# A change to a kernel

A Trainium2 kernel in raw Bass. Each change is traced through the code before it is run; then its result is given, and at the end why.

## The inputs

From the reference program:

~~~python
D_MODEL = 1024
BATCH = 1
SEQ = 256
DEPTH = 2
HEAD_DIM = 64
MIX_WIDTH = D_MODEL
MOBA_HEADS = 6
MLSTM_HEADS = 4
SWA_Q_HEADS = 6
SWA_KV_HEADS = 2
MOBA_WIDTH = MOBA_HEADS * HEAD_DIM
MLSTM_WIDTH = MLSTM_HEADS * HEAD_DIM
SWA_Q_WIDTH = SWA_Q_HEADS * HEAD_DIM
SWA_KV_WIDTH = SWA_KV_HEADS * HEAD_DIM
MOBA_BLOCK = 256
MOBA_TOPK = 3
MOBA_Q_CHUNK = 64
MLSTM_CHUNK = 64
CONV_WIDTH = 4
SWA_WINDOW = 128
ROPE_THETA = 10000.0
D_FF = 4 * D_MODEL
NORM_EPS = 1e-6
IN_SPLITS = (MOBA_WIDTH, MOBA_WIDTH, MOBA_WIDTH, SWA_Q_WIDTH, SWA_KV_WIDTH, SWA_KV_WIDTH, 2 * MLSTM_WIDTH, MLSTM_WIDTH, MLSTM_WIDTH, MLSTM_HEADS, MLSTM_HEADS)
IN_WIDTH = sum(IN_SPLITS)
GRID_W = 64
CTX_LEN = 256
N_Q_HEADS = 8
N_KV_HEADS = 2
GQA_GROUP = N_Q_HEADS // N_KV_HEADS
ATTN_WIDTH = N_Q_HEADS * HEAD_DIM
KV_WIDTH = N_KV_HEADS * HEAD_DIM
CONV_GROUPS = 4
CONV_WIDTH_2 = CONV_GROUPS * 64
CONV_K = 3
FOURIER_GROUPS = 4
FOURIER_GROUP_DIM = 64
N_BRANCHES = 3
D_FF_2 = 4 * D_MODEL
Q_BLOCK = 128
def setup_inputs(seed=0):
    out = dict(first_inputs(seed))
    for name, value in second_inputs(seed + 1).items():
        if name != "x":
            out[name + "_2"] = value
    return out
def setup_inputs(seed=0):
    import zlib
    import numpy as np
    out = dict(_drawn_inputs(seed))
    spreads = {}
    factors = {'conv_b': 4.109,
     'igate_b': 41.654,
     'mlstm_norm': 4.577,
     'moba_q_norm': 8.0,
     'moba_k_norm': 8.0,
     'swa_q_norm': 8.0,
     'swa_k_norm': 8.0,
     'swa_sinks': 3.645,
     'ctx_2': 8.0,
     'c_ctx_2': 3.045,
     'b_mod_2': 4.688,
     'g_norm1_2': 4.441,
     'g_norm2_2': 3.526,
     'g_q_2': 8.0,
     'g_k_2': 8.0}
    for name, (base, spread) in spreads.items():
        noise = np.random.default_rng([zlib.crc32(name.encode()), seed]).standard_normal(out[name].shape)
        drawn = base * np.exp(spread * noise) if base else spread * noise
        out[name] = __import__('jax').numpy.asarray(drawn.astype(out[name].dtype))
    for name, factor in factors.items():
        out[name] = (out[name] * factor).astype(out[name].dtype)
    return out
~~~

## The kernel

This version passes the check below. Parts that the changes do not touch are left out, as marked.

~~~python
from contextlib import ExitStack
from itertools import islice
import numpy as np
import concourse.bass as bass
from concourse import mybir
F32 = mybir.dt.float32
F32R = mybir.dt.float32r
ALU = mybir.AluOpType
ACT = mybir.ActivationFunctionType
AX_X = mybir.AxisListType.X
P = 128
D = 1024
KT = D // P
S = 256
NT = S // P
DEPTH = 2
DH = 64
# ... lines 18 to 20 left out
MOBA_H, ML_H, SWA_H, SWA_KV = 6, 4, 6, 2
C_MQ, C_MV, C_SQ, C_SV = 0, 2 * MOBA_H * DH, 3 * MOBA_H * DH, 3 * MOBA_H * DH + (SWA_H + SWA_KV) * DH
# ... lines 23 to 51 left out
M_SH, M_SC, M_GT = (0, 24), (8, 32), (16, 40)
# ... lines 53 to 56 left out
        self.c, self.here, self.step, self.n = c, groups > 0, step, 2 * groups
# ... lines 58 to 67 left out
        self.m_in = Slot(c, 2 * (l > 0))
# ... lines 69 to 78 left out
        self.p, self.layer, self.stream = p, (0, 0, 1)[p], (1, 0, 0)[p]
# ... lines 80 to 82 left out
        self.m_in = Slot(self.c, 2 * (p != 1))
        self.mod_bank = 2 if mini else 0
# ... lines 85 to 93 left out
        self.src = SRC1 * DEPTH + p + mini
# ... lines 95 to 111 left out
PASSES = []
# ... lines 113 to 115 left out
NO_SLOT = Slot(0, 0)
# ... lines 117 to 121 left out
        self.q, self.stream = q, 1 if mini else q.stream
        self.src, self.t, self.norm, self.pow = ((q.src - 1, q.t - 4, q.norm - 1, q.pow - 2) if mini else
                                                 (q.src, q.t, q.norm, q.pow))
# ... lines 125 to 127 left out
NORM_STEPS = [STEPS1 * l for l in range(DEPTH)]
K_ID, K_ONE, K_TRI = 0, 128, 256
K_M = 384
# ... lines 131 to 135 left out
def shape_constants():
# ... lines 137 to 141 left out
    low = np.float32(-1e30)
# ... lines 143 to 170 left out
def build(nc, a, out):
    with ExitStack() as ctx:
# ... lines 173 to 179 left out
        def sem(name):
            return ctx.enter_context(nc.semaphore(name))
# ... lines 182 to 185 left out
        X = sb("X", [P, NT, D])
        at_ah = at[0]
        AHL = sb("AHL", [P, KT, 2, S], F32R)
        AH, AL = AHL[:, :, 0, :], AHL[:, :, 1, :]
        at_yn = at[0]
        YN = sb("YN", [P, NT, D])
# ... lines 192 to 200 left out
        CT = sb("CT", [P, K_W])
        PAR = sb("PAR", [P, 256])
        MOD = sb("MOD", [P, DEPTH, 48, 2])
# ... lines 204 to 246 left out
        TMP = sb("TMP", [P, 2, 512], F32, at_pm)
# ... lines 248 to 261 left out
        TM = sb("TM", [P, 2, 512], F32, at_pt)
# ... lines 263 to 265 left out
        CTX = sb("CTX", [P, NT, D])
# ... lines 267 to 279 left out
        IDM = CT[:, K_ID:K_ID + P]
        ONES = CT[:, K_ONE:K_ONE + P]
        TRI = CT[:, K_TRI:K_TRI + P]
        PS = ctx.enter_context(nc.psum_tensor("PS", [P, 8, 512], F32))
# ... lines 284 to 292 left out
        s_gfree = sem("group_evacuated")
        s_ufree = sem("ubank_evacuated")
# ... lines 295 to 304 left out
        s_dv = sem("dve_chain")
# ... lines 306 to 319 left out
        s_src = sem("transpose_source")
        s_tp = sem("transposed")
        s_thi = sem("activation_high")
        s_tlo = sem("activation_low")
# ... lines 324 to 329 left out
        s_sm = sem("scores_masked")
        s_nb = sem("row_max")
        s_e = sem("exp_done")
        s_pt = sem("probs_transposed")
        s_pe = sem("probs_copied")
        s_o = sem("head_output")
        s_oe = sem("head_output_copied")
        s_ok = sem("first_heads_kept")
        s_oh = sem("head_output_high")
        s_ps = sem("probs_scaled")
        s_ht = sem("mlstm_h_turned")
        s_hth = sem("mlstm_h_high")
        s_htl = sem("mlstm_h_low")
        s_ske = sem("sink_in")
        s_sko = sem("sink_exp")
        s_cv = sem("conv_done")
        s_sg = sem("conv_sigmoid")
        s_lqk = sem("mlstm_qk")
        s_ga = sem("gate_abs")
        s_gl = sem("gate_log")
        s_lf = sem("log_forget")
        s_b = sem("cum_forget")
        s_dg = sem("diag_e")
        s_eb = sem("e_rows")
        s_me = sem("mlstm_exponent")
        s_mex = sem("mlstm_weights")
# ... lines 356 to 446 left out
        def chunks2(q):
# ... lines 448 to 450 left out
            yield from mod_chunks(q.m_in)
# ... lines 452 to 467 left out
            yield next(chunks)
            yield from mod_chunks(q.m_mlp)
            yield from chunks
        LP = PASSES[-1]
        NCH = LP.end
        def wide(i, j):
            return i > 0 or j > 1
        def copies(q, i, j):
            return 14 * q + 4 * i + j - 1
# ... lines 477 to 483 stand in the diff
            return norm_scale(e.q, 0, e.stream)
        def norm_scale(q, n, stream):
            return (lambda k: SCL[:, q.layer, n, k, stream:stream + 1],
                    lambda k: MOD[:, q.layer, M_SH[n] + k, stream:stream + 1])
        def pair_of(k):
            return 2 * (k - 11)
        def head_tile(v):
            return 2 * (v // 4) + v % 2, v % 4 // 2
        def probs(h):
            return PM[:, h % 2, 0:384] if h // 2 % 2 == 0 else PMB[:, h % 2, :]
        def turned_heads(pair):
            out = PS[:, 2, S * (pair % 2):S * (pair % 2) + S]
            return out, out if pair else YN[:, 1, 640:896], AH[:, pair, :], AL[:, pair, :]
        block = ctx.enter_context(nc.Block())
        @block.sync
        def _(sp):
            for t in range(NT):
                sp.dma_start(X[:, t, :], a["x"][0, P * t:P * t + P, :]).then_inc(s_xin[t], 16)
            def const(dst, src):
                sp.dma_start(dst, src).then_inc(s_cst, 16)
# ... lines 504 to 512 left out
            def load(c, src, kt, n):
# ... lines 514 to 516 left out
                sp.dma_start(dst, src).then_inc(s_raw[c % RAW_N], 16)
            n_row = [0]
            def rows(dst, src):
                sp.dma_start(dst, src.partition_broadcast(P)).then_inc(s_row, 16)
# ... lines 521 to 529 left out
            for l in range(DEPTH):
                for k, (src, kt, n) in enumerate(chunks1(l)):
# ... lines 532 to 538 left out
                    if c == LAYERS[-1].c_mlp:
                        sp.wait_ge(s_src, SRC1 * l + 3)
# ... lines 541 to 548 left out
        def _(pool):
# ... lines 550 to 564 left out
            pool.wait_ge(s_src, SRC1 * DEPTH - 1)
# ... lines 566 to 576 left out
        def _(act):
# ... lines 578 to 580 left out
            def link(ins):
                chain[0] += 1
                ins.then_inc(s_av, 1)
                act.wait_ge(s_av, chain[0])
            def const(dst, src):
                act.dma_start(dst, src).then_inc(s_cst, 16)
# ... lines 587 to 606 left out
            def sum_squares(src, free=None, m=NO_SLOT, junk=YN, tiles=range(NT)):
                for half in range(2):
                    if half:
                        spare(m, 0)
                    if free:
                        act.wait_ge(s_gfree, free - 1 + half)
                    cols = slice(512 * half, 512 * half + 512)
                    for t in tiles:
                        out = YN[:, t, cols] if junk is YN else junk[:, 2 * (NT * half + t):2 * (NT * half + t) + 2, :]
                        last = nc.scalar.activation(out, src[:, t, cols], ACT.Square, scale=D ** -0.5,
                                                    accum_out=SSQ[:, half, t:t + 1])
                last.then_inc(s_ss, 1)
            def high(n, scale=None, shift=None, steps=range(4)):
                for s in steps:
                    act.wait_ge(s_tp, n + s - steps[0] + 1)
                    dst = AH[:, 2 * s:2 * s + 2, :]
                    if scale is None:
# ... lines 624 to 629 stand in the diff
                                                    PS[:, norm_bank(n, s), 256 * j:256 * j + 256], ACT.Identity,
                                                    scale=scale(2 * s + j),
                                                    bias=0.0 if shift is None else shift(2 * s + j))
                    if whole:
                        last.then_inc(s_thi, 1)
                    else:
                        link(last)
                        cast(dst, out).then_inc(s_thi, 1)
            def copy_group(pair, c, dst, n):
                act.wait_ge(s_used, c + 1 + HL_N)
                for t in range(NT):
                    last = cast(dst[:, t, :], PS[:, 2 * pair + t, 0:n])
                last.then_inc(s_gfree, 1)
            def spare(m, j):
                if m.here:
                    ahead(m.at(j))
            def rows_out(m, bank, chunks=True):
                if m.here:
                    act.wait_ge(s_used, m.at(m.n - 1) + 1 + HL_N)
                    cast(ROWS[:, :], PS[:, bank, :]).then_inc(s_mrow, 1)
# ... lines 650 to 652 left out
            def mlp(q, c, u, late=NO_SLOT):
                e = EARLY.get(q)
                for i in range(4):
                    for j in range(8):
# ... lines 657 to 673 left out
                        if j < 4:
                            if wide(i, j):
                                act.wait_ge(s_ufree, u + 4 * i + j + 1 + 2)
# ... lines 677 to 686 left out
            for l in range(DEPTH):
                L = LAYERS[l]
                c0, g0, u0, t0, h0 = L.c_in, GR1 * l, UC1 * l, STEPS1 * l, 12 * l
# ... lines 690 to 698 left out
                else:
                    act.wait_ge(s_gfree, g0 + 1)
# ... lines 701 to 706 left out
                    act.wait_ge(s_gfree, g0 + 2)
# ... lines 708 to 724 left out
                for k in range(8):
# ... lines 726 to 729 left out
                    if k in (1, 2):
# ... lines 731 to 739 left out
                        last.then_inc(s_ufree, 1)
                    if k == 4:
                        copy_group(1, c0 + k, Z[:, :, 0:512], 512)
                        act.wait_ge(s_gfree, g0 + 4)
                        nc.scalar.activation(QK[:, :, 0:8, :].rearrange("p t h d -> p t (h d)"),
                                             Z[:, :, 0:512], ACT.Square).then_inc(s_sqa, 1)
                    if k == 5:
                        copy_group(0, c0 + k, Z[:, :, 512:768], 256)
                        act.wait_ge(s_gfree, g0 + 5)
                        nc.scalar.activation(QK[:, :, 8:12, :].rearrange("p t h d -> p t (h d)"),
                                             Z[:, :, 512:768], ACT.Square).then_inc(s_sq, 1)
                    if k == 6:
                        act.wait_ge(s_gfree, g0 + 3)
# ... lines 753 to 756 left out
                        nc.scalar.activation(GT2[:, :, :], GT2[:, :, :], ACT.Exp, scale=-1.0).then_inc(s_exm, 1)
# ... lines 758 to 786 left out
                def mlstm_high():
                    act.wait_ge(s_ht, l + 1)
                    cast(AH[:, 3, :], PS[:, 5, 0:S]).then_inc(s_hth, 1)
                def heads_out(pair):
                    act.wait_ge(s_o, 6 * l + pair + 1 + 1)
                    col = 2 * DH * pair if pair < MOBA_H // 2 else 2 * DH * pair + DH * ML_H
# ... lines 793 to 807 left out
                act.wait_ge(s_gfree, g0 + 7)
# ... lines 809 to 816 left out
                act.wait_ge(s_gfree, g0 + 8)
# ... lines 818 to 852 left out
            def keys_out(qk, j, ctx, bank):
                act.wait_ge(s_qt2, j + 1)
                cast(KTB[:, :, S * ctx:S * ctx + S],
                     PS[:, bank, :].rearrange("p (a n) -> p a n", a=2)).then_inc(s_qc2, 1)
            def gate_diagonals(q, n, dg):
                act.wait_ge(s_modc, 12 * q.layer + 6 * n + 6)
                for k in range(8):
                    last = nc.scalar.activation(dg[:, k, :], IDM, ACT.Identity,
                                                scale=MOD[:, q.layer, M_GT[n] + k, q.stream:q.stream + 1])
                last.then_inc(s_dgb, 1)
            def gate_rows(n, banks, factor):
                act.wait_ge(s_gt, n + 1)
                for j in range(2):
                    last = nc.scalar.activation(GTB[:, 512 * j:512 * j + 512], PS[:, banks[j], :], ACT.Identity,
                                                scale=factor)
# ... lines 868 to 873 left out
            def normed_high(q, t, scale, shift):
# ... lines 875 to 879 left out
                for b in range(2):
                    if b:
                        act.wait_ge(s_tv, 3 * q.p + 1)
                    cast(AH[:, 4 * b:4 * b + 4, 128 * t:128 * t + 128],
                         TMP[:, b, :].rearrange("p (a n) -> p a n", a=4)).then_inc(s_th, 1)
            def last_high(q, scale, shift):
                for g in range(4):
# ... lines 887 to 895 left out
                    cast(AH[:, 2 * g:2 * g + 2, 128:256], part).then_inc(s_th, 1)
# ... lines 897 to 903 left out
            for q in PASSES:
                c0, g0, R = q.c_in, q.g, CTX if q.stream else X
                n = 256 if q.stream else 512
                def pair(v0):
# ... lines 908 to 913 left out
                    for v in (v0, v0 + 1):
                        h, t = head_tile(v)
                        act.wait_ge(s_r2, q.att + v + 1)
                        nc.scalar.activation(PM[:, v % 2, 0:n], PM[:, v % 2, 0:n], ACT.Identity,
                                             scale=RN2[:, h, t:t + 1]).then_inc(s_e2, 1)
# ... lines 919 to 923 left out
                if q.mini:
# ... lines 925 to 928 left out
                    act.wait_ge(s_gfree, q.g + 2)
# ... lines 930 to 947 left out
                for k in range(19):
# ... lines 949 to 951 left out
                    if k == 18:
# ... lines 953 to 956 left out
                        cast(AH[:, 2:4, :], YF[:, :, :]).then_inc(s_yh, 1)
                    if k == 0 and not q.mini:
                        act.wait_ge(s_gfree, q.g + 2)
                    if k < 3:
                        act.wait_ge(s_used, q.ck(k) + 1 + HL_N)
                        cast(UB[:, k, :, :].rearrange("p a n -> p (a n)"), PS[:, 4 + (q.u + k) % 2, :]).then_inc(s_ufree, 1)
# ... lines 963 to 968 left out
                    if k == 6:
                        copy_group(0, q.ck(k), ZN[:, :, N_K:1024], 256)
                        act.wait_ge(s_gfree, g0 + 3 + 2)
# ... lines 972 to 993 left out
                    if k >= 8 and k % 2 == 0:
# ... lines 995 to 999 left out
                        last.then_inc(s_gfree, 1)
# ... lines 1001 to 1007 left out
                cast(AH[:, 4:8, :], YT[:, :, :]).then_inc(s_ath, 1)
# ... lines 1009 to 1027 left out
            for half in range(2):
# ... lines 1029 to 1032 left out
                act.wait_ge(s_gfree, LP.g + GR2 - 1 + half + 2)
# ... lines 1034 to 1039 left out
        def _(dve):
            chain = [0]
            def link(ins):
                chain[0] += 1
                ins.then_inc(s_dv, 1)
                dve.wait_ge(s_dv, chain[0])
# ... lines 1046 to 1049 left out
            def split(c):
                dve.wait_ge(s_hi, NTH[c] + 1)
                n = chunk_words(c)
                tt(LO[:, c % RAW_N, 0:n], RAW[:, c % RAW_N, 0:n], HI[:, NTH[c] % HL_N, 0:n].bitcast(F32),
                   ALU.subtract).then_inc(s_lo, 1)
# ... lines 1055 to 1057 left out
            def norm(n, m, src):
# ... lines 1059 to 1061 left out
                for t in range(NT):
                    last = ts(YN[:, t, :], src[:, t, :], RS[:, t:t + 1], None, ALU.mult)
                last.then_inc(s_src, 1)
            def low(n, scale=None, shift=None, steps=range(4)):
                first = n - steps[0] if n - steps[0] in NORM_STEPS else n
                for s in steps:
                    d, bank = 2 * s, norm_bank(first, s)
                    hi = AH[:, d:d + 2, :].bitcast(F32)
                    lo = AL[:, d:d + 2, :]
                    dve.wait_ge(s_thi, n + s - steps[0] + 1)
                    full = PS[:, bank, :] if scale is None else TMP[:, s % 2, :]
                    full = full.rearrange("p (a n) -> p a n", a=2)
                    if scale is not None and shift is not None and vector_scales(s, shift):
                        for j in range(2):
                            last = ts(TMP[:, s % 2, 256 * j:256 * j + 256], PS[:, bank, 256 * j:256 * j + 256],
                                      scale(d + j), shift(d + j), ALU.mult, ALU.add)
                        link(last)
                    if scale is not None and shift is None:
                        for j in range(2):
                            last = stt(lo[:, j, :], PS[:, bank, 256 * j:256 * j + 256], scale(d + j), hi[:, j, :],
                                       ALU.mult, ALU.subtract)
# ... lines 1083 to 1088 stand in the diff
                dve.wait_ge(s_rs, m + 1)
                tt(VAR[:, :], RS[:, 0:NT], RS[:, 0:NT], ALU.mult).then_inc(s_src, 1)
            def add_last(c, q, res=X, gate=None, g=None, var=None, norm_next=False):
                cols = slice(512, 1024)
                for t in range(NT):
                    if t:
                        dve.wait_ge(s_used, c + 1 + HL_N)
                    else:
                        dve.wait_ge(s_lx, q + 1)
                    src = PS[:, 2 + t, :]
                    if gate is not None:
                        if t == 0:
                            dve.wait_ge(s_gfree, g + 2)
                        link(tt(TM[:, t, :], src, gate[:, cols], ALU.mult))
                        src = TM[:, t, :]
                    if var is None:
                        last = tt(res[:, t, cols], src, res[:, t, cols], ALU.add)
                    else:
                        last = stt(res[:, t, cols], src, var[:, t:t + 1], res[:, t, cols], ALU.mult, ALU.add)
                    last.then_inc(s_gfree if t else s_lxa, 1)
# ... lines 1109 to 1111 left out
            def add_group(c, half, res=X, gate=None, g=None, var=None):
                dve.wait_ge(s_used, c + 1 + HL_N)
                cols = slice(512 * half, 512 * half + 512)
                src = [PS[:, 2 * half + t, :] for t in range(NT)]
                if gate is not None:
                    dve.wait_ge(s_gfree, g + 2)
# ... lines 1118 to 1120 left out
                    src = [TM[:, t, :] for t in range(NT)]
# ... lines 1122 to 1126 left out
                last.then_inc(s_gfree, 1)
# ... lines 1128 to 1152 left out
            def mlp(q, c, u, m, later=None):
                e = EARLY.get(q)
                for i in range(4):
                    for j in range(8):
                        if j < 4 and wide(i, j):
# ... lines 1158 to 1160 left out
                            tt(up, up, PS[:, b:b + 2, 256:512], ALU.add).then_inc(s_ufree, 1)
# ... lines 1162 to 1172 left out
                        if j < 4:
# ... lines 1174 to 1178 left out
                            else:
                                stt(U2[:, j % 2, :], PS[:, 4 + (u + j) % 2, :], 0.0, RL[:, j % 2, :], ALU.max,
                                    ALU.mult).then_inc(s_ufree, 1)
                                dve.wait_ge(s_ufree, u + 4 * i + j + 1 + 2)
                            dve.wait_ge(s_hh, 16 * q + 4 * i + j + 1)
                            tt(HIDL[:, j // 2, cols:cols + 2, :].rearrange("p a n -> p (a n)"),
                               U2[:, j % 2, :], hid.bitcast(F32), ALU.subtract).then_inc(s_hl, 1)
# ... lines 1186 to 1193 left out
            for t, (rstd, normed) in enumerate(((s_rsf, s_srcf), (s_rs, s_src))):
                dve.wait_ge(rstd, 1)
                ts(YN[:, t, :], X[:, t, :], RS[:, t:t + 1], None, ALU.mult).then_inc(normed, 1)
            dve.wait_ge(s_hif, 1)
            tt(LO[:, 0, 0:4 * LOG], RAW[:, 0, 0:4 * LOG], HI[:, 0, 0:4 * LOG].bitcast(F32), ALU.subtract).then_inc(s_lof, 1)
            dve.wait_ge(s_hi, 1)
            tt(LO[:, 0, 4 * LOG:SW], RAW[:, 0, 4 * LOG:SW], HI[:, 0, 4 * LOG:SW].bitcast(F32),
               ALU.subtract).then_inc(s_lo, 1)
# ... lines 1202 to 1204 left out
            for l in range(DEPTH):
                L = LAYERS[l]
                c0, g0, u0, t0, h0 = L.c_in, GR1 * l, UC1 * l, STEPS1 * l, 12 * l
                if l:
                    dve.wait_ge(s_rsf, l + 1)
                    ts(YN[:, 0, :], X[:, 0, :], RS[:, 0:1], None, ALU.mult).then_inc(s_srcf, 1)
# ... lines 1211 to 1213 left out
                    ts(YN[:, 1, :], X[:, 1, :], RS[:, 1:2], None, ALU.mult).then_inc(s_src, 1)
                    r, i, n = c0 % RAW_N, NTH[c0] % HL_N, 4 * LOG
                    dve.wait_ge(s_hif, l + 1)
                    tt(LO[:, r, 0:n], RAW[:, r, 0:n], HI[:, i, 0:n].bitcast(F32), ALU.subtract).then_inc(s_lof, 1)
                    low(t0, lambda k: PAR[:, 8 * l + k:8 * l + k + 1], steps=(0,))
                    dve.wait_ge(s_hi, NTH[c0] + 1)
                    tt(LO[:, r, n:SW], RAW[:, r, n:SW], HI[:, i, n:SW].bitcast(F32), ALU.subtract).then_inc(s_lo, 1)
# ... lines 1221 to 1277 left out
                def gates():
                    dve.wait_ge(s_gfree, g0 + 3)
# ... lines 1280 to 1282 left out
                    stt(GT2[:, :, :], f, 0.0, GT1[:, :, :], ALU.min, ALU.subtract).then_inc(s_lf, 1)
# ... lines 1284 to 1327 left out
                dve.wait_ge(s_ufree, u0 + 2 + 2)
# ... lines 1329 to 1340 left out
                def weigh():
                    dve.wait_ge(s_mex, l + 1)
                    dve.wait_ge(s_ms3, l + 1)
                    for j in range(3):
                        for b in range(2):
                            m = ME[:, j, b:ML_H:2, :]
                            col = 256 * (j % 2)
# ... lines 1348 to 1358 left out
                def heads_low(pair):
                    dve.wait_ge(s_oh, 3 * l + pair + 1)
                    _, out, hi, lo = turned_heads(pair)
                    tt(lo, out, hi.bitcast(F32), ALU.subtract).then_inc(s_oe, 1)
                def invert(h1, n):
                    link(nc.vector.reciprocal(RIN[:, h1:h1 + n, :], SUM[:, h1:h1 + n, :]))
                def divide(h1, n):
                    col = DH * h1 if h1 < MOBA_H else DH * (h1 + ML_H)
# ... lines 1367 to 1435 left out
                tt(YN[:, :, MOBA_H * DH:(MOBA_H + ML_H) * DH], HM[:, :, :],
                   MN[:, l:l + 1, :].to_broadcast((P, NT, ML_H * DH)), ALU.mult).then_inc(s_src, 1)
# ... lines 1438 to 1448 left out
                divide(10, 2).then_inc(s_src, 1)
                split(L.c_o + 1)
                dve.wait_ge(s_hth, l + 1)
                tt(AL[:, 3, :], PS[:, 5, 0:S], AH[:, 3, :].bitcast(F32), ALU.subtract).then_inc(s_htl, 1)
# ... lines 1453 to 1514 left out
            def merged_low(q, t):
                for b in range(2):
                    part = slice(4 * b, 4 * b + 4), slice(128 * t, 128 * t + 128)
                    dve.wait_ge(s_th, q.tile(0, t, b) + 1)
                    tt(AL[:, part[0], part[1]], PS[:, 6 + b, :].rearrange("p (a n) -> p a n", a=4),
                       AH[:, part[0], part[1]].bitcast(F32), ALU.subtract).then_inc(s_tl, 1)
            def normed_low(q, t, scale, shift):
# ... lines 1522 to 1526 left out
                for b in range(2):
                    part = slice(4 * b, 4 * b + 4), slice(128 * t, 128 * t + 128)
                    dve.wait_ge(s_th, q.tile(1, t, b) + 1)
                    tt(AL[:, part[0], part[1]], TMP[:, b, :].rearrange("p (a n) -> p a n", a=4),
                       AH[:, part[0], part[1]].bitcast(F32), ALU.subtract).then_inc(s_tl, 1)
            def last_low(q, scale, shift):
                def part(g):
                    return TMP[:, g // 2, 256 * (g % 2):256 * (g % 2) + 256].rearrange("p (a n) -> p a n", a=2)
                for h in range(2):
# ... lines 1536 to 1541 left out
                    for b in (2 * h, 2 * h + 1):
                        dve.wait_ge(s_th, q.tile(1, 1, b) + 1)
                        tt(AL[:, 2 * b:2 * b + 2, 128:256], part(b), AH[:, 2 * b:2 * b + 2, 128:256].bitcast(F32),
                           ALU.subtract).then_inc(s_tl, 1)
            def tile_norm(q, t, R):
# ... lines 1547 to 1549 left out
                ts(YN[:, t, :], R[:, t, :], RS[:, t:t + 1], None, ALU.mult).then_inc(s_nt, 1)
            for q in PASSES:
                c0, g0, R = q.c_in, q.g, CTX if q.stream else X
                n = 256 if q.stream else 512
# ... lines 1554 to 1560 left out
                        h, t = head_tile(v)
                        dve.wait_ge(s_x2, q.att + v + 1 + 2)
                        nc.vector.reciprocal(RN2[:, h, t:t + 1], SM2[:, h, t:t + 1]).then_inc(s_r2, 1)
                        if v >= 2:
                            turned_out(v - 2)
                def turned_out(v):
                    dve.wait_ge(s_t2, q.att + v + 1 + 2)
                    dve.wait_ge(s_o2, 8 * q.p + v // 2 + 1)
                    nc.vector.tensor_copy(PTS[:, v % 2, 0:n], PS[:, 6 + v % 2, 0:n]).then_inc(s_p2, 1)
                if q.mini:
# ... lines 1571 to 1577 stand in the diff
                    head_norm(q, q.pow, 8, True)
                else:
                    spare(q.m_in, 0, 1, 2, 3)
                for k in range(19):
                    ahead(q.ck(k))
                    if k == MOD_K + q.m_o.n:
                        mod_out(q.m_o, 3)
                    if k == 0:
                        mod_out(q.m_in, q.mod_bank)
                        if q.mini:
                            norm_scales(1, 1)
                    if k == 18:
                        dve.wait_ge(s_yh, q.p + 1)
                        tt(AL[:, 0:2, :], YC[:, :, :], AH[:, 0:2, :].bitcast(F32), ALU.subtract)
                        tt(AL[:, 2:4, :], YF[:, :, :], AH[:, 2:4, :].bitcast(F32), ALU.subtract).then_inc(s_yl, 1)
                    if k == 3:
                        dve.wait_ge(s_ufree, q.u + 3 + 2)
# ... lines 1595 to 1599 left out
                    if k in (4, 5):
# ... lines 1601 to 1604 left out
                        if k == 5:
                            tt(YC[:, :, :], YC[:, :, :], UB[:, 0, :, :], ALU.mult).then_inc(s_yc, 1)
                            dve.wait_ge(s_gfree, g0 + 1 + 2)
# ... lines 1608 to 1636 left out
                tt(AL[:, 4:8, :], YT[:, :, :], AH[:, 4:8, :].bitcast(F32), ALU.subtract).then_inc(s_atl, 1)
# ... lines 1638 to 1655 left out
                normed_low(q, 0, *norm_scale(q, 1, q.stream))
                output_step(q, 1, 1, R)
                tile_norm(q, 1, R)
                last_low(q, *norm_scale(q, 1, q.stream))
# ... lines 1660 to 1663 left out
                add_group(q.c_mlp + 30 + q.m_mlp.n, 0, R, GTB, g0 + 9)
                add_last(q.c_mlp + 31 + q.m_mlp.n, q.mlp, R, GTB, g0 + 10)
        @block.tensor
        def _(pe):
            mm = nc.tensor.matmul
            def idle_products(bank, *columns, at=K_M):
                for n in columns:
                    mm(PS[:, bank, 0:n], ONES, CT[:, at:at + n], start=True, stop=True)
            pe.wait_ge(s_ct, 16)
            idle_products(3, 384, 384, 384, at=0)
            pe.wait_ge(s_cst, 16 * N_CONST)
# ... lines 1675 to 1694 stand in the diff
                        for t in range(NT):
                            col = 128 * (2 * (s + first) + k)
                            last = nc.tensor.transpose(PS[:, norm_bank(n, s + first), 256 * k + 128 * t:256 * k + 128 * t + 128],
                                                       src[:, t, col:col + 128], IDM)
                    last.then_inc(s_tp, 1)
                return n
            def tile_by_tile(l, n, m, bank):
                if m.here:
                    for j in range(3):
                        mod_chunk(m, j, bank)
                for t in range(NT):
                    if t:
                        pe.wait_ge(s_src, SRC1 * l + 1)
                    else:
                        pe.wait_ge(s_srcf, l + 1)
                    for s in range(4):
                        for k in range(2):
                            col = 256 * s + 128 * k
                            last = nc.tensor.transpose(PS[:, norm_bank(n, s), 256 * k + 128 * t:256 * k + 128 * t + 128],
                                                       YN[:, t, col:col + 128], IDM)
                        if t:
                            last.then_inc(s_tp, 1)
                if m.here:
# ... lines 1718 to 1723 stand in the diff
                    pe.wait_ge(s_tlo, n + s + 1)
                    for k in range(2):
                        for t in range(NT):
                            col = 128 * (2 * s + k)
                            last = nc.tensor.transpose(PS[:, 6 + s % 2, 256 * k + 128 * t:256 * k + 128 * t + 128],
                                                       X[:, t, col:col + 128], IDM)
                    last.then_inc(s_tp, 1)
            def tile_split(n, j):
                if n is not None and j % 2 == 0:
                    pe.wait_ge(s_tlo, n + j // 2 + 1 + 2)
# ... lines 1734 to 1739 left out
            def tokens_out(c, bank, kt, n, ah, al, first, last, ts=None, tile=0, tiles=range(NT), half=False, apart=False):
# ... lines 1741 to 1743 left out
                for t in tiles:
                    o = PS[:, bank + t, 0:n]
# ... lines 1746 to 1768 left out
            def first_features(c, u, ts, free):
                for j in range(2):
                    pe.wait_ge(s_ufree, u + j + 1)
# ... lines 1772 to 1802 left out
            def group(g, c, n=512):
                pe.wait_ge(s_gfree, g + 1)
# ... lines 1805 to 1820 left out
            def mod_chunk(m, j, bank, signal=True):
                c, at = m.at(j), C_AT - 2 * (j // 2)
                pe.wait_ge(s_raw[c % RAW_N], 16 * (c // RAW_N + 1))
                for k in range(4):
                    last = mm(PS[32 * k:32 * k + 32, bank, :], C32[:, 4 * (j % 2) + k, at:at + 32],
                              RAW[:, c % RAW_N, 512 * k:512 * k + 512], start=j == 0, stop=j == m.n - 1)
                if signal:
                    last.then_inc(s_used, 1)
# ... lines 1829 to 1839 left out
            def mlp(q, c, u, m, ts, free=None, tiles=None):
# ... lines 1841 to 1843 left out
                for i in range(4):
                    for j in range(2 if free and i == 0 else 0, 4):
                        pe.wait_ge(s_ufree, u + 4 * i + j + 1)
                        first = i == 0 and j == 0
# ... lines 1848 to 1858 left out
                    for j in range(4):
# ... lines 1860 to 1863 left out
                        if e and i == 3 and j == 0:
                            pe.wait_ge(s_ufree, u + 4 * i + 2 + 1 + 2)
                        if e and i == 3 and j < 3:
                            transposes(e.src, e.t + j + (j > 0), YN, ((0, 1), (2,), (3,))[j], first=j + (j > 0))
            for l in range(DEPTH):
                L = LAYERS[l]
                c0, g0, u0, t0, h0 = L.c_in, GR1 * l, UC1 * l, STEPS1 * l, 12 * l
                pe.wait_ge(s_ufree, u0 + 2)
                pe.wait_ge(s_gfree, g0 + 2)
# ... lines 1873 to 1875 left out
                for j in range(2):
                    pe.wait_ge(s_ufree, u0 + j + 1)
# ... lines 1878 to 1931 left out
                def values(pair):
# ... lines 1933 to 1936 left out
                    if pair < MOBA_H // 2:
                        pe.wait_ge(s_pe, h0 + 2 * pair + 2 + 2)
                        out = turned_heads(pair)[0]
                        for t in range(NT):
                            for h in (2 * pair, 2 * pair + 1):
                                col = C_MV + DH * h
# ... lines 1943 to 1947 left out
                    for h in (2 * pair, 2 * pair + 1):
                        col = C_MV + DH * h if h < MOBA_H else C_SV + DH * ((h - 6) // 3)
# ... lines 1950 to 1967 left out
                def turn_mlstm():
                    pe.wait_ge(s_src, SRC1 * l + 2)
# ... lines 1970 to 1978 left out
                pe.wait_ge(s_gfree, g0 + 3)
                tokens_out(c0 + 5, 0, KT, 256, AH, AL, True, True)
                pe.wait_ge(s_gfree, g0 + 4)
                half_group(c0 + 6, 1, 0)
                half_group(c0 + 7, 1, 1)
                pe.wait_ge(s_gfree, g0 + 5)
                half_tile(c0 + 8, 0, 0, 0)
                pe.wait_ge(s_lqk, l + 1)
                pe.wait_ge(s_ufree, u0 + 2 + 2)
                for j, (t, s) in enumerate(((0, 0), (1, 0), (1, 1))):
                    for h in range(ML_H):
                        r = 64 * (h % 2)
                        col = 256 * (j % 2) + 128 * (h // 2)
# ... lines 1992 to 1996 left out
                pe.wait_ge(s_gfree, g0 + 6)
# ... lines 1998 to 2011 left out
                pe.wait_ge(s_gfree, g0 + 7)
# ... lines 2013 to 2025 left out
                pe.wait_ge(s_gfree, g0 + 8)
# ... lines 2027 to 2067 left out
                pe.wait_ge(s_tlo, ts + 1 + 2)
                out_part(L.c_o + 1, (0, 1), rows=4)
                pe.wait_ge(s_tlo, ts + 2 + 2)
# ... lines 2071 to 2077 left out
            def turn_heads(n, steps):
                for j, (h, bank) in enumerate(steps):
                    pe.wait_ge(s_qc2, n + (2 if len(steps) == 1 else j + 1 if j < 2 else 2))
# ... lines 2081 to 2093 left out
            def merge_tile(q, t, n):
# ... lines 2095 to 2101 left out
                elif step % 16 == 0:
                    pe.wait_ge(s_gfree, q.g + 9 + 2)
# ... lines 2104 to 2148 left out
            for q in PASSES:
                c0, g0 = q.c_in, q.g
                qt0 = 3 * q.p + (1 if q.mini else 0)
                n = 256 if q.stream else 512
                def scores2(v0):
                    for v in (v0, v0 + 1):
                        pe.wait_ge(s_x2, q.att + v + 1)
                    for v in (v0, v0 + 1):
                        h, t = head_tile(v)
                        r = 64 * (h % 2)
                        mm(PS[:, 4 + v % 2, 0:n], QT2[r:r + 64, h // 2, 128 * t:128 * t + 128],
                           KTB[r:r + 64, 0 if h // 4 == h % 2 else 1, 2 * S - n if q.stream else 0:2 * S],
                           start=True, stop=True).then_inc(s_s2, 1)
                def turn2(v0):
                    for v in (v0, v0 + 1):
                        pe.wait_ge(s_e2, q.att + v + 1)
                        pe.wait_ge(s_p2, q.att + v + 1)
                        for j in range(n // 128):
                            last = nc.tensor.transpose(PS[:, 6 + v % 2, 128 * j:128 * j + 128],
                                                       PM[:, v % 2, 128 * j:128 * j + 128], IDM)
                        last.then_inc(s_t2, 1)
                def values2(v0):
                    m, t = divmod(v0 // 2, 2)
                    pe.wait_ge(s_p2, q.att + v0 + 2 + 2)
                    pe.wait_ge(s_oe2, 4 * q.p + m + 1)
                    for j in range(n // 128):
                        for e in range(2):
                            last = mm(PS[DH * e:DH * e + DH, 2, 128 * t:128 * t + 128],
                                      VB[:, j + 2 * q.stream, DH * (m // 2):DH * (m // 2) + DH],
                                      PTS[:, e, 128 * j:128 * j + 128], start=j == 0, stop=j == n // 128 - 1)
                    last.then_inc(s_o2, 1)
                if q.mini:
                    pe.wait_ge(s_gfree, g0 - 1 + 1)
# ... lines 2182 to 2188 stand in the diff
                        mod_chunk(q.m_in, j, q.mod_bank)
                for k in range(3):
                    pe.wait_ge(s_ufree, q.u + k + 1)
                    features_out(c0 + k, 4 + (q.u + k) % 2, AH, AL, None if k else ts)
                    if k == 1 and q.mini:
                        pe.wait_ge(s_qw2, q.qk)
                        turn_heads(qt0 - 1, ((8, 6),))
                    if k == 0:
                        mod_columns(q.m_in, q.mod_bank)
                if not q.mini:
                    mod_done(q.m_in)
                pe.wait_ge(s_gfree, g0 + 1)
                tokens_out(c0 + 3, 0, KT, 256, AH, AL, True, True)
                pe.wait_ge(s_gfree, g0 + 2)
                if q.mini:
                    mod_done(q.m_in)
                for h in range(2):
                    half_group(c0 + 4 + h, 1, h)
                pe.wait_ge(s_gfree, g0 + 3)
                tokens_out(c0 + 6, 0, KT, 256, AH, AL, True, True)
# ... lines 2209 to 2216 left out
                for k in range(7, 19):
                    if k % 2:
                        pe.wait_ge(s_gfree, g0 + GATE_EVACS[(k - 7) // 2] + 2)
# ... lines 2220 to 2229 left out
                    if k == 10:
                        pe.wait_ge(s_qw2, q.qk + 1)
                        pe.wait_ge(s_fyc, q.p + 1)
                        pe.wait_ge(s_ufree, q.u + 3 + 2)
# ... lines 2234 to 2243 left out
                    if MOD_K <= k < MOD_K + q.m_o.n:
                        j = k - MOD_K
                        if j == 0:
                            pe.wait_ge(s_gfree, g0 + 5 + 2)
# ... lines 2248 to 2312 left out
~~~

## The check

Each version is built for the chip and then run in the instruction-level simulator with its race detector on. The run must end, and the outputs must be finite and agree with the reference within bounds. A version can fail by a data race, a semaphore race, a deadlock, NaN or inf, wrong values, a read of memory that it has not written, or a refusal by the build. The simulator fills memory that was never written with NaN and refuses most reads of bytes that still belong to an earlier tile. The race detector takes semaphore waits and drains, with what follows from them, as order. Queue order serves between TensorE's matmuls and transposes, except in the row-tile case below; on another engine it does not order a compute instruction's write after an earlier compute instruction's read, whatever the distance. It also counts as data races, when nothing orders them, two engines on one PSUM bank and 32-partition quadrant, reads included; two matmuls from different row tiles of one tiling mode into one bank and quadrant; and two Pool instructions in which different Q7 cores both read or both write the same 16 partitions, the cores being counted from each operand's start partition. A wait on an engine's compute instruction covers its earlier compute instructions. Most reads of SBUF or PSUM bytes last written under another tensor's name are refused, padding included.

## Change 1, to the kernel above

~~~diff
--- before.py
+++ after.py
@@ -477,7 +477,7 @@
         def wide_banks(j):
             return 4 if j % 2 else 6
         def norm_bank(n, s):
-            return 4 + s if n in NORM_STEPS else 6 + s % 2
+            return 4 + s if n in NORM_STEPS or n == LP.t else 6 + s % 2
         def vector_scales(s, shift):
             return shift is None or s % 2 == 1
         def scaled_by(e):
@@ -624,6 +624,8 @@
                         cast(dst, PS[:, norm_bank(n, s), :].rearrange("p (a n) -> p a n", a=2)).then_inc(s_thi, 1)
                         continue
                     whole = vector_scales(s, shift)
+                    if not whole and s == 2 and n == LP.t:
+                        act.wait_ge(s_tlo, n + 1 + 2)
                     out = dst if whole else TMP[:, s % 2, :].rearrange("p (a n) -> p a n", a=2)
                     for j in range(2):
                         last = nc.scalar.activation(out[:, j, :],
@@ -1083,6 +1085,23 @@
                         last.then_inc(s_tlo, 1)
                     else:
                         tt(lo, full, hi, ALU.subtract).then_inc(s_tlo, 1)
+            def shifted_low(n, scale, shift):
+                def moved(s):
+                    dve.wait_ge(s_tp, n + s + 1)
+                    for j in range(2):
+                        last = ts(TMP[:, 1, 256 * j:256 * j + 256], PS[:, norm_bank(n, s), 256 * j:256 * j + 256],
+                                  scale(2 * s + j), shift(2 * s + j), ALU.mult, ALU.add)
+                    link(last)
+                def rest(s):
+                    dve.wait_ge(s_thi, n + s + 1)
+                    tt(AL[:, 2 * s:2 * s + 2, :], TMP[:, s % 2, :].rearrange("p (a n) -> p a n", a=2),
+                       AH[:, 2 * s:2 * s + 2, :].bitcast(F32), ALU.subtract).then_inc(s_tlo, 1)
+                moved(1)
+                rest(0)
+                rest(1)
+                moved(3)
+                rest(2)
+                rest(3)
             def inverse_variance(n, m):
                 dve.wait_ge(s_ss, n + 1)
                 stt(MS[:, 0:2], SSQ[:, 0, :], EPS, SSQ[:, 1, :], ALU.add, ALU.add).then_inc(s_ms, 1)
@@ -1571,7 +1590,7 @@
                     ahead(q.c - 1)
                     norm(q.norm, q.pow - 1, R)
                     spare(q.m_in, 0, 1)
-                    low(q.t, *norm_scale(q, 0, q.stream))
+                    shifted_low(q.t, *norm_scale(q, 0, q.stream))
                     spare(q.m_in, 2)
                     head_squares(q, q.qk - 1, 8)
                     spare(q.m_in, 3)
@@ -1675,20 +1694,9 @@
             nc.tensor.transpose(PS[:, 2, 0:120], PR0[0:120, :], IDM[0:120, 0:120])
             nc.tensor.transpose(PS[:, 2, 128:236], PR1[0:108, :], IDM[0:108, 0:108]).then_inc(s_par, 1)
             idle_products(3, 384, at=0)
-            def transposes(source, n, src, steps=range(4), m=NO_SLOT, bank=2, first=0, free=0, idle=()):
-                if m.here:
-                    if free:
-                        pe.wait_ge(s_gfree, free)
-                    for j in range(3):
-                        mod_chunk(m, j, bank)
-                if idle:
-                    idle_products(*idle[0])
+            def transposes(source, n, src, steps=range(4), first=0):
                 pe.wait_ge(s_src, source + 1)
                 for s in range(len(steps)):
-                    if m.here and s == 2:
-                        mod_chunk(m, 3, bank)
-                        if idle:
-                            idle_products(*idle[1])
                     if n:
                         pe.wait_ge(s_tlo, n + s + 1)
                     for k in range(2):
@@ -1718,6 +1726,22 @@
                     mod_chunk(m, 3, bank)
                 else:
                     idle_products(3, 384, 384, at=0)
+            def four_banks(q):
+                pe.wait_ge(s_gfree, q.g + 1)
+                for j in range(3):
+                    mod_chunk(q.m_in, j, q.mod_bank)
+                idle_products(3, 128)
+                pe.wait_ge(s_ufree, q.u + 2)
+                pe.wait_ge(s_tlo, q.t + 2)
+                pe.wait_ge(s_src, q.src + 1)
+                for s in range(4):
+                    for k in range(2):
+                        for t in range(NT):
+                            col = 128 * (2 * s + k)
+                            last = nc.tensor.transpose(PS[:, norm_bank(q.t, s), 256 * k + 128 * t:256 * k + 128 * t + 128],
+                                                       YN[:, t, col:col + 128], IDM)
+                    last.then_inc(s_tp, 1)
+                mod_chunk(q.m_in, 3, q.mod_bank)
             def residual_turned(free, n, steps):
                 pe.wait_ge(s_gfree, free)
                 for s in steps:
@@ -2182,7 +2206,7 @@
                     tokens_out(q.c - 1, 0, KT, 256, AH, AL, True, True, q.t - 4)
                 ts = q.t
                 if q.mini:
-                    transposes(q.src, q.t, YN, m=q.m_in, bank=q.mod_bank, free=g0 + 1, idle=((5, 128), (5, 512, 256)))
+                    four_banks(q)
                 elif q.m_in.here:
                     for j in range(q.m_in.n):
                         pe.wait_ge(s_gfree, g0 + 1)
~~~

### Trace

1. The hunks, in order.
 - `norm_bank` gives banks 4 to 7 when `n == LP.t`.
 - `high` gains `act.wait_ge(s_tlo, n + 1 + 2)` at step 2 of `LP.t`, before `TMP[:, 0]` is rewritten.
 - DVE gains `shifted_low`, with `moved` (reads PSUM, writes `TMP[:, 1]`) and `rest` (writes `AL`, increments `s_tlo`).
 - The mini pass on DVE calls `shifted_low` in place of `low`.
 - `transposes` on TensorE loses its `m`, `bank`, `free` and `idle` parameters.
 - TensorE gains `four_banks`: mod chunks, an idle product in bank 3, three waits, then four transpose steps, each incrementing `s_tp`.
 - The mini pass on TensorE calls `four_banks(q)`.

2. Which pass this is. `self.mod_bank = 2 if mini else 0` and the `q.t - 4` of the early norm belong to the mini pass. `LP = PASSES[-1]` fits the mini pass: pass 2, layer 1, stream 0. The early steps use `e.t`, `e.t + 2` and `e.t + 3`, which here reach at most `q.t - 1`, so none equals `LP.t` and they keep banks 6 and 7.

3. Are banks 4 to 7 free when `four_banks` writes them? `tile_split` waits `n + j // 2 + 1 + 2`, so low step i being done means `s_tlo >= i + 3`. The wait `s_tlo >= q.t + 2` therefore covers step `q.t - 1`, the last early step, and with it the banks 6 and 7 reads by DVE. Since `low` waited on `s_thi` for each step, the ScalarE reads are covered too. For banks 4 and 5, `s_ufree >= q.u + 2` with the same offset of 2 covers unit `q.u - 1`, the last MLP unit. This closes.

4. Is bank 6 rewritten too early? `turn_heads(qt0 - 1, ((8, 6),))` comes at k = 1. At k = 0, `features_out` is given `ts = q.t`. `tile_split` then waits for `s_tlo` up to `q.t + 3 + 3` if every j from 0 to 7 is visited, though its caller's loop is left out. On that reading, step 2's readers are done before bank 6 is reused.

5. Can the new waits form a cycle? TensorE issues all four steps without waiting on the new low steps. `moved(1)` needs `s_tp >= n + 2`, `rest(0)` needs `s_thi >= n + 1`, and ScalarE step 2 needs `s_tlo >= n + 3`, which `rest(0)` supplies after ScalarE step 0. `rest(2)` then needs ScalarE step 2, which nothing later blocks. Mod chunk 3 now follows the transposes and precedes `features_out`, and it still comes after chunks 0 to 2 of its group in bank 2. No cycle appears.

6. ScalarE's reads for step 1. `vector_scales(1, shift)` is true, so `whole` is true and `out = dst`. ScalarE waits `act.wait_ge(s_tp, n + s - steps[0] + 1)`, that is `s_tp >= n + 2`, and reads `PS[:, norm_bank(n, s), ...]`, bank 5, on all four quadrants, with two activations writing `AH`. The last one increments `s_thi`.

7. DVE's reads for step 1. `moved(1)` waits `dve.wait_ge(s_tp, n + s + 1)`, also `s_tp >= n + 2`, and its two `ts` instructions read bank 5 on all 128 partitions. Does anything order these against ScalarE's reads? The old `low` had `dve.wait_ge(s_thi, n + s + 1)` ahead of its `ts`. In `shifted_low` that wait stands only in `rest`, after `moved`. `moved(1)` is the first call, so no earlier `s_thi` wait of this norm covers it. In the other direction, ScalarE steps 0 and 1 wait only for `s_tp`, plus a `link` on their own semaphore; the new `s_tlo` wait is for s == 2. Neither engine waits for the other. The Trainium skill's PSUM page says ScalarE-read with VectorE-read on one bank and quadrant collides in hardware, and the check counts reads as well. This is an unordered pair on bank 5.

8. Step 3, bank 7. `moved(3)` waits `s_tp >= n + 4`, and the preceding `rest(1)` gives only `s_thi >= n + 2`. ScalarE step 3 reads bank 7 after `s_tp >= n + 4` and, through step 2, `s_tlo >= n + 3`, which is `rest(0)`. Again neither waits for the other, so the same conflict stands on bank 7. Steps 0 and 2 are clean: DVE takes them from `TMP[:, 0]` after `s_thi` and does not read their banks.

9. `TMP` reuse. ScalarE step 2 rewrites `TMP[:, 0]` after `s_tlo >= n + 3`, so `rest(0)` has finished reading. For `TMP[:, 1]`, `rest(1)` reads it and `moved(3)` writes it next on DVE. The wait of `moved(3)` is on `s_tp >= n + 4`; `four_banks` issues step 3 without waiting for `rest(1)`. DVE queue order does not order a write after an earlier read in this check, so this is a second unordered pair. In the old form `transposes` waited `s_tlo >= n + s + 1` at s = 3, which was step 1's completion; the four banks remove that wait. The first `moved(1)` is safe: its `s_tp` count follows TensorE's `s_tlo >= q.t + 2`, so the early reads of `TMP[:, 1]` are over.

10. Operands. `ts` has one PSUM input and a `TMP` output in F32; the scalars come from `SCL` and `MOD`, as before. The numbers would come out the same by arithmetic, and no memory is added.

11. Weighing. The bank 5 conflict is between reads released by the same `s_tp` count with no order either way, so it is present on every schedule as far as the semaphores tell. Bank 7 and `TMP[:, 1]` add two more. No hang or build refusal was found ahead of them. The forecast is a data race, first on PSUM bank 5 between ScalarE's step 1 and `moved(1)`.

Verdict before the run: it fails with a data race (chance of passing: 4 in 100).

### Result

The version failed with a data race.

~~~text
PsumBankConflict: PSUM bank conflict (core 0): Activation READ(PS) and the earlier DVE READ(PS) both use PSUM bank 5, partitions 0-31, and nothing orders them: the earlier instruction is DVE instruction #1127 and engine Activation is only synchronized with DVE instructions through #1124.
Prior Instruction I-5470 : DVE TensorScalarPtr out=[dt.float32@TMP_104_set+768:[[1024, 128], [1, 256]]] in=[dt.float32@PS_set+2816:[[4096, 128], [1, 256]], dt.float32@SCL_88_set+38:[[64, 128], [1, 1]], dt.float32@MOD_62_set+102:[[192, 128], [1, 1]]] op0=AluOpType.mult reverse0=False op1=AluOpType.add reverse1=False apply_transpose=False is_tensor_scalar_addr=False is_scalar_tensor_tensor=False is_tensor_tensor_scan=False negate_second_output=False  update:S[dve_chain]++1
Current Instruction I-2788 : ACT Activation wait:S[transposed]>=34 out=[dt.float32r@AHL_53_set+1024:[[4096, 128], [1, 256]]] in=[dt.float32@PS_set+2560:[[4096, 128], [1, 256]], dt.float32@MOD_62_set+100:[[192, 128], [1, 1]], dt.float32@SCL_88_set+36:[[64, 128], [1, 1]], 0] func=ActivationFunctionType.Identity 
~~~

## Trying a fix

Step 7: DVE #1127, I-5470, is the second `ts` of `moved(1)`; Activation I-2788 waits only for `s_tp` at 34, and both use bank 5. `moved` must wait for `s_thi`, which also mends step 8. Step 9's `TMP[:, 1]` reuse needs `s_tlo` at `n + 4`.

~~~diff
--- before.py
+++ after.py
@@ -1088,5 +1088,5 @@
             def shifted_low(n, scale, shift):
                 def moved(s):
-                    dve.wait_ge(s_tp, n + s + 1)
+                    dve.wait_ge(s_thi, n + s + 1)
                     for j in range(2):
                         last = ts(TMP[:, 1, 256 * j:256 * j + 256], PS[:, norm_bank(n, s), 256 * j:256 * j + 256],
@@ -1100,4 +1100,5 @@
                 rest(0)
                 rest(1)
+                dve.wait_ge(s_tlo, n + 1 + 1 + 2)
                 moved(3)
                 rest(2)
~~~

ScalarE finishes each odd bank before DVE reads it, and its own `s_tp` wait is carried through `s_thi`. `rest(1)` finishes before `TMP[:, 1]` is rewritten. No cycle follows: ScalarE step 3 needs `rest(0)` at most, and `rest(1)` precedes the new `s_tlo` wait. The four-bank scheme stays. The remaining risk is a hidden conflict at the idle product in bank 3 or in a left-out reader of banks 4 to 7. Chance of passing: 86 in 100.

The patched version passed the check.

The run confirms that the patched version passes; it was not run on a chip. It orders the reads of banks 5 and 7 and the rewrite of `TMP[:, 1]`, a cure, though no run tested either hunk alone. "`moved` must wait for `s_thi`" is too strong: ScalarE could wait for `moved` instead. Given up is `moved` reading ahead of ScalarE, and `rest(2)` now also waits for ScalarE's step 3.

## Why change 1 failed

The check counts two engines on one PSUM bank and quadrant as a data race, reads included, unless waits order them. A shared `s_tp` count only releases both engines. Before the change, `low` had `dve.wait_ge(s_thi, n + s + 1)` ahead of its `ts` calls, and that wait protected the bank.

A run on the chip could go wrong: by the Trainium skill's PSUM page, such reads raise `PSUM_COLLISION` when they overlap, mostly with wrong data. Whether these two overlap in time was not run.

The trace in hindsight. Step 7 decided it, and steps 8 and 9 hold by the code, though the message reports neither the pair on bank 7 nor the reuse of `TMP[:, 1]`. The patched version has neither pair: `s_thi` covers bank 7, and `dve.wait_ge(s_tlo, n + 1 + 1 + 2)` is n + 4, the count after `rest(1)`. Step 2's identification of the pass leaned on left-out lines; the offsets SCL 36 and MOD 100 fit layer 1, stream 0, k = 2. Step 4 also rested on a left-out caller. The trace did not examine bank 3, used by the new idle product; the passing run reported no conflict there.

To carry over. When a change moves a PSUM read ahead of a semaphore wait to start it sooner, check whether that wait also kept another engine's read or write of the same bank and quadrant apart, and whether extra banks remove a wait that guarded a shared scratch slot.
